# A change to a kernel

A Trainium2 kernel in raw Bass. Each change is traced through the code before it is run; then its result is given, and at the end why.

## The inputs

From the reference program:

~~~python
D_MODEL = 1024
BATCH = 1
SEQ = 512
DEPTH = 2
N_GROUPS = 4
GROUP_WIDTH = D_MODEL // N_GROUPS
D_MIX = N_GROUPS * GROUP_WIDTH
CONV_KERNEL = 31
MLA_HEADS = 4
MLA_NOPE = 64
MLA_ROPE = 32
MLA_V = GROUP_WIDTH // MLA_HEADS
MLA_Q_RANK = 192
MLA_KV_RANK = 128
DIFF_HEADS = 4
DIFF_HALF = GROUP_WIDTH // DIFF_HEADS // 2
DIFF_V = 2 * DIFF_HALF
POOL_WINDOWS = (2, 4, 8, 16)
POOL_GROUPS = len(POOL_WINDOWS)
POOL_CH = GROUP_WIDTH // POOL_GROUPS
REL_BUCKETS = 32
REL_MAX_DIST = 128
MEM_LEN = 256
XA_HEADS = 4
XA_HEAD_DIM = D_MODEL // XA_HEADS
D_FF = 2816
FFN_CONV = 3
QBLK = 128
ROPE_BASE = 10000.0
NEG_INF = -1e30
IN_SIZES = (2 * GROUP_WIDTH,
            MLA_Q_RANK, MLA_KV_RANK, MLA_ROPE,
            GROUP_WIDTH, GROUP_WIDTH, GROUP_WIDTH,
            GROUP_WIDTH)
D_IN = sum(IN_SIZES)
IN_SPLITS = tuple(int(s) for s in np.cumsum(IN_SIZES)[:-1])
kernel_name = 'hybrid_parallel_head_group_block'
~~~

The reference program's inputs, by name, type and shape:

~~~text
x: float32 [1, 512, 1024]
mem: float32 [1, 256, 1024]
positions: int32 [512]
rel_bias: float32 [32, 4]
norm_mix: float32 [2, 1024]
w_in: float32 [2, 1024, 1888]
w_out: float32 [2, 1024, 1024]
conv_dw: float32 [2, 31, 256]
conv_dw_b: float32 [2, 256]
conv_ln_g: float32 [2, 256]
conv_ln_b: float32 [2, 256]
conv_pw: float32 [2, 256, 256]
conv_pw_b: float32 [2, 256]
mla_q_norm: float32 [2, 192]
mla_w_uq: float32 [2, 192, 384]
mla_kv_norm: float32 [2, 128]
mla_w_ukv: float32 [2, 128, 512]
diff_lq1: float32 [2, 32]
diff_lk1: float32 [2, 32]
diff_lq2: float32 [2, 32]
diff_lk2: float32 [2, 32]
diff_subln: float32 [2, 64]
pool_w: float32 [2, 4, 64, 64]
pool_scale: float32 [2, 256]
norm_xa: float32 [2, 1024]
mem_norm: float32 [2, 1024]
xa_wq: float32 [2, 1024, 1024]
xa_wk: float32 [2, 1024, 1024]
xa_wv: float32 [2, 1024, 1024]
xa_wo: float32 [2, 1024, 1024]
norm_ffn: float32 [2, 1024]
ffn_up: float32 [2, 1024, 5632]
ffn_dw: float32 [2, 3, 5632]
ffn_dw_b: float32 [2, 5632]
ffn_down: float32 [2, 2816, 1024]
norm_final: float32 [1024]
~~~

## The kernel

This version passes the check below. Parts that the changes do not touch are left out, as marked.

~~~python
from contextlib import ExitStack
import math
import numpy as np
import concourse.bass as bass
from concourse import mybir
F32 = mybir.dt.float32
F32R = mybir.dt.float32r
BF16 = mybir.dt.bfloat16
I32 = mybir.dt.int32
ACT = mybir.ActivationFunctionType
ALU = mybir.AluOpType
AX = mybir.AxisListType
P = 128
D = 1024
S = 512
# ... lines 16 to 31 left out
N_IN, N_WK, N_WV, N_OUT, N_WQ, N_WO, N_UP = 0, 15, 23, 31, 39, 47, 55
# ... lines 33 to 36 left out
N_LAST = N_UP + GROUPS * N_GROUP
N_END = N_LAST + 2 * REST + KT
GROUP_TILES = [GROUP] * GROUPS + [REST]
VCOLS = {}
_n = 0
for _name, _w in (("g_next", 8), ("conv_b", 2), ("ln_g", 2), ("ln_b", 2), ("pw_b", 2), ("qn", 2),
                  ("kvn", 1), ("subln", 1), ("li", 1), ("one_li", 1), ("pscale", 2), ("g_xa", 8),
                  ("g_mem", 8), ("g_ffn", 8), ("dw", 2 * TAPS), ("lam", 4 * 32), ("ffn", 8 * FT)):
    VCOLS[_name] = _n
    _n += _w
NV = _n
CCOLS = {}
_n = 0
for _name, _w in (("ident", P), ("ones", P), ("bones", P), ("pair", P), ("invf", 1), ("phase", 1),
                  ("phase_rad", 1), ("sign", 1), ("tb", 1), ("invw", 2), ("inv16", 32), ("eps6", 1),
                  ("eps5", 1), ("rel", 4), ("relprev", 4),
                  ("keep", 1), ("ahead", 1), ("turn", 1), ("rel0", 1), ("g0", 8)):
    CCOLS[_name] = _n
    _n += _w
NCC = _n
SW_UQ0, SW_UQ1, SW_K, SW_V, SW_PW, SW_POOL, NSW = 0, 512, 1024, 1280, 1536, 2048, 2304
# ... lines 58 to 76 stand in the diff
    V_BEFORE[_name] = _same[-1] if _same else None
V_FREED = {owner: [n for n, o in V_USES if o == owner] for owner in ("dve", "act", "root")}
ROOTS = V_FREED["root"]
PAIR_ENDS = ("mla0", "mla1", "diff0", "diff1")
# ... lines 81 to 87 stand in the diff
STEPS = 38
def pair_step(n):
    return 2 * n + 5 + int(n % 4 == 0)
def tile_at(u):
    return 2 * (u // 8) + u % 2, u // 2 % 4, u % 2
PAIR_AT = {pair_step(n): n for n in range(16)}
class Steps:
    def __init__(self, eng, sem):
        self.eng, self.sem, self.base, self.n = eng, sem, 0, 0
    def __call__(self, ins):
        self.n += 1
        ins.then_inc(self.sem, 1)
        self.eng.wait_ge(self.sem, self.base + self.n)
    def enter(self, base):
        self.saved, self.base, self.n = self.n, base, 0
    def leave(self, per, times):
        assert self.n == per, (self.n, per)
        self.n, self.base = self.saved + per * times, 0
def block_program(nc, xT, memT, pos, const, vecs, small, w_first, w_main, w_up, w_down, w_last, out):
    with ExitStack() as ctx:
        sem_list = []
# ... lines 109 to 128 left out
        b_hi, bh_at = sb("b_hi", [P, KT, S], F32R)
        b_lo, bl_at = sb("b_lo", [P, KT, S], F32R)
# ... lines 131 to 200 left out
        psum = ctx.enter_context(nc.psum_tensor("psum", [P, 8, 512], F32))
# ... lines 202 to 214 left out
        v_full, v_dve, v_act = sem("v_full"), sem("v_freed_by_dve"), sem("v_freed_by_act")
# ... lines 216 to 218 left out
        root, root_inv = sem("root_of_stat"), sem("root_inverted")
# ... lines 220 to 230 left out
        ud_done = sem("pool_differences")
        y_hi, y_lo = sem("y_hi"), sem("y_lo")
# ... lines 233 to 252 left out
        with nc.Block() as block:
# ... lines 254 to 278 left out
            def _(act):
# ... lines 280 to 306 left out
                act.activation(mroot[:], SC[0][:, 0:M], ACT.Sqrt, bias=c("eps6"), scale=1.0 / D).then_inc(root, 1)
                evicts(4, 6)
                act.wait_ge(angles, 1)
                act.activation(rope[64:P, :], rtmp[64:P, :], ACT.Sin).then_inc(root, 1)
                evicts(6, 8)
            @block.gpsimd
            def _(pool):
# ... lines 314 to 339 left out
                step(pool.tensor_scalar(turns, turns, magic, None, ALU.subtract))
# ... lines 341 to 354 left out
                pool.wait_ge(root, 2)
                pool.tensor_scalar(rope[rows, :], rope[rows, :], col("sign"), None, ALU.mult).then_inc(pads, 1)
            @block.vector
            def _(dve):
# ... lines 359 to 362 left out
                step(dve.tensor_tensor(delta[:], c("rel", 0, 4), c("relprev", 0, 4), ALU.subtract))
# ... lines 364 to 373 left out
                step(dve.tensor_scalar(posf[:, S:S + P], posf[:, S:S + P], c("turn"), c("tb"), ALU.mult, ALU.subtract))
                dve.wait_ge(tab_hi, 1)
                dve.tensor_tensor(ll[:], lf[:], lh[:].bitcast(F32), ALU.subtract).then_inc(tab_lo, 1)
# ... lines 377 to 386 left out
                def lower_x(k):
                    dve.wait_ge(x_hi, k + 1)
                    at = bass.ds(k, 1)
                    dve.scalar_tensor_tensor(a_lo[:, at, :], x_sb[:, at, :], cst[:, bass.ds(k + CCOLS["g0"], 1)],
                                             a_hi[:, at, :].bitcast(F32), ALU.mult, ALU.subtract).then_inc(x_lo, 1)
# ... lines 392 to 401 left out
                dve.wait_ge(root, 1)
# ... lines 403 to 429 left out
        with nc.Fori(0, L) as layer:
            with nc.Block() as block:
                def loads(n, b):
                    return (n - b) * 8
                def g_free(eng, n, owner):
                    if owner == "act":
                        eng.wait_ge(g_act, n - 2 - N_WK + 1)
                    else:
                        eng.wait_ge(g_dve, g_dve_count(n - 2, owner))
                def g_dve_count(n, phase):
                    return n + 1 if phase == "in" else n + 1 - (N_OUT - N_WK)
                @block.sync
                def _(sp):
# ... lines 443 to 454 left out
                    for n in range(4, N_WK):
                        load(n, n % 2, w_main[layer, IN_ORDER[n]])
                    loads_of(N_WK, 10, w_main, src_base=N_WK)
                    def load_bias(u):
                        if u in (0, 1):
                            sp.wait_ge(acc_done, 2)
                        elif u == 2:
                            sp.wait_ge(v_full, V_AT["stat_kv"] + 1)
                        elif u == 3:
                            sp.wait_ge(g_dve, N_WK)
# ... lines 465 to 468 left out
                    for n in range(25, 35):
                        load(n, n % 2, w_main[layer, n])
                        for u in BIAS_AFTER.get(n, ()):
# ... lines 472 to 485 left out
                def _(pool):
# ... lines 487 to 490 left out
                    def window_sums(i):
                        pool.wait_ge(g_dve, 8 + i)
                        u = ud[:, i, :]
                        step(pool.tensor_tensor(psa[:, 0:526], u[:, 1:527], u[:, 0:526], ALU.add))
                        if i == 0:
                            step(pool.tensor_tensor(psb[64:P, 0:524], psa[64:P, 2:526], psa[64:P, 0:524], ALU.add))
                        else:
                            step(pool.tensor_tensor(psb[:, 0:524], psa[:, 2:526], psa[:, 0:524], ALU.add))
                            step(pool.tensor_tensor(psa[:, 0:520], psb[:, 4:524], psb[:, 0:520], ALU.add))
                            step(pool.tensor_tensor(psb[64:P, 0:512], psa[64:P, 8:520], psa[64:P, 0:512], ALU.add))
                    def window_differences(i):
                        u = ud[:, i, :]
                        if i == 0:
                            wins = ((slice(0, 64), psa, 14), (slice(64, P), psb, 12))
                        else:
                            wins = ((slice(0, 64), psa, 8), (slice(64, P), psb, 0))
                        for rows, win, o in wins:
                            inv16 = cst[rows, CCOLS["inv16"] + 16 * i:CCOLS["inv16"] + 16 * i + 16]
                            invw = cst[rows, CCOLS["invw"] + i:CCOLS["invw"] + i + 1]
                            pool.tensor_tensor(win[rows, o:o + 16], win[rows, o:o + 16], inv16, ALU.mult)
                            step(pool.tensor_scalar(win[rows, o + 16:o + S], win[rows, o + 16:o + S], invw, None,
                                                    ALU.mult))
                            pool.tensor_tensor(u[rows, PPAD:PPAD + S], win[rows, o:o + S], u[rows, PPAD:PPAD + S],
                                               ALU.subtract).then_inc(ud_done, 1)
                        pool.wait_ge(ud_done, 2 * i + 2)
                    def upper(n):
                        pool.wait_ge(w_load[n % 2], loads(n, n % 2))
                        pool.wait_ge(g_full, n - 1)
                        pool.wait_ge(w_hi, n)
                        pool.tensor_copy(wh[:, n % 2].rearrange("p k m -> p (k m)"), raw[:, n % 2, :]).then_inc(w_hi, 1)
                    def lower(n):
                        pool.wait_ge(w_hi, n + 1)
                        pool.wait_ge(w_lo, n)
                        pool.tensor_tensor(wl[:, n % 2].rearrange("p k m -> p (k m)"), raw[:, n % 2, :],
                                           wh[:, n % 2].rearrange("p k m -> p (k m)").bitcast(F32),
                                           ALU.subtract).then_inc(w_lo, 1)
                    def sum_squares(norm):
                        for k in range(KT):
                            n = norm * KT + k
                            pool.wait_ge(sq_in, n + 1)
                            if k == 0:
                                pool.tensor_copy(ssum[:], sqx[:, 0, :]).then_inc(ss_in, 1)
# ... lines 533 to 546 stand in the diff
                    sum_squares(1)
                    sum_squares(2)
                @block.scalar
                def _(act):
                    def hi(n, b=None, width=KT * P):
                        b = n % 2 if b is None else b
                        if not isinstance(n, int) or n >= 2:
                            act.wait_ge(w_load[b], loads(n, b))
                            act.wait_ge(g_full, n - 1)
                        act.activation(wh[:, b].rearrange("p k m -> p (k m)")[:, 0:width], raw[:, b, 0:width],
                                       ACT.Copy).then_inc(w_hi, 1)
                    def v_wait(name):
                        act.wait_ge(v_full, V_AT[name] + 1)
                        return V[V_BANK[name]]
                    def roots(name, eps, scale, cols=4):
                        act.activation(thin[:, ROOTS.index(name), 0:cols], v_wait(name)[:, 0:cols], ACT.Sqrt, bias=eps,
                                       scale=scale).then_inc(root, 1)
                    def row_of(name):
                        act.activation(rbc[:], v_wait(f"{name}_row"), ACT.Copy).then_inc(v_act, 1)
                    def split_x(i, norm, gain):
                        n = norm * KT + i
# ... lines 568 to 593 left out
                    ps = v_wait("kr")
                    act.activation(km[64:P, :, :], ps[64:P, :].rearrange("p (o s) -> p o s", o=1)
                                   .broadcast_to([64, 4, S]), ACT.Copy).then_inc(v_act, 1)
                    for h in range(4):
                        act.activation(km[0:64, h, :], v_wait(f"kn{h}")[0:64, :], ACT.Copy).then_inc(v_act, 1)
                    for i in range(2):
                        act.activation(vm[:, 2 * i:2 * i + 2, :], v_wait(f"vm{i}").rearrange("p (t f) -> p t f", t=2),
# ... lines 601 to 606 left out
                    def pair_used(n):
                        if n % 4 < 3:
                            act.wait_ge(pv_done, 3 * (n // 4) + n % 4 + 1)
                        else:
                            act.wait_ge(v_full, V_AT[PAIR_ENDS[n // 4]] + 1)
# ... lines 612 to 616 left out
                        act.wait_ge(t_full, u + 1)
                        if u >= 4:
                            pair_used(u // 2 - 2)
                        act.activation(ptr[:, u % 4], TR[u % 2].rearrange("p (k q) -> p k q", k=4),
                                       ACT.Copy).then_inc(t_free, 1)
                    for t in range(STEPS):
                        if t < 16:
                            exp_map(t)
                        elif t < 32:
                            exp_map(2 * t - 16)
                            exp_map(2 * t - 15)
                        if 1 <= t < 17:
                            scale_rows(t - 1)
                        if TURN_LAG <= t < 32 + TURN_LAG:
                            evict_pt(t - TURN_LAG)
                        if t == 2:
                            act.wait_ge(memf_in, 16)
                            for k in range(KT):
                                if k < KT - 1:
                                    act.wait_ge(a_used, k + 1)
                                else:
# ... lines 638 to 649 stand in the diff
                        if t == 10:
                            act.wait_ge(lam_in, 2)
                            act.activation(lam[:, 2:4], lam[:, 0:2], ACT.Exp).then_inc(lam_e, 1)
# ... lines 653 to 672 stand in the diff
                            i = t // 8 - 3
                            act.activation(sqx[:, 0, :], v_wait(f"diff{i}"), ACT.Square).then_inc(sub_sq, 1)
                            if i == 1:
                                act.wait_ge(y_lo, 1)
                            act.activation(sqx[:, 1, :], V[V_BANK[f"diff{i}"]], ACT.Copy).then_inc(v_act, 1)
                        if t in VX_AT:
                            g = VX_AT[t]
                            act.activation(vx[:, :, GW * g:GW * g + GW],
                                           v_wait(f"vx{g}").rearrange("p (m f) -> p m f", m=2), ACT.Copy).then_inc(v_act, 1)
                        if t in (29, 37):
                            i = t // 37
                            roots(f"sub{i}", c("eps5"), 1.0 / 64, 8)
                        if t in (32, 37):
                            i = int(t == 37)
                            act.wait_ge(v_dve, V_FREED["dve"].index(f"sub{i}_row") + 1)
                            act.activation(b_hi[:, 4 + i, :], sqx[:, 1, :], ACT.Copy).then_inc(y_hi, 1)
                        n = CHUNK_AT.get(t)
                        if n is not None and n + 2 not in POOL_HI:
# ... lines 691 to 698 stand in the diff
                            act.activation(kx[:, n - N_WK, :] if i < 0 else vxt[:, i % 2, :], G[n % 2][:, 0:M],
                                           ACT.Copy).then_inc(g_act, 1)
                    act.wait_ge(w_hi, N_OUT + 2)
                    for i in range(KT):
                        n = N_OUT + i
                        hi(n + 2)
                        act.wait_ge(g_dve, g_dve_count(n, "out"))
                        split_x(i, 0, v("g_xa", i))
                    hi(N_WQ + 2)
                    roots("stat_xa", c("eps6"), 1.0 / D)
                    row_of("stat_xa")
                    for n in range(N_WQ + 1, N_WO):
                        hi(n + 2)
                    for t in range(11):
                        if t < 8:
                            act.wait_ge(xmax, t + 1)
                            act.wait_ge(t_full, 32 + t - 3 if t >= 4 else 32)
                            for q in range(2):
                                k = 2 * t + q
                                act.activation(ering[:, t % 4, M * q:M * q + M], SC[t % 2][:, M * q:M * q + M], ACT.Exp,
                                               bias=xneg[:, k:k + 1], accum_out=sums[:, 48 + k:49 + k]).then_inc(e_done, 1)
                        if 2 <= t < 10:
                            u = t - 2
                            act.wait_ge(t_full, 32 + u + 1)
                            act.wait_ge(v_full, V_AT[("diff1", "diff1", "xo1", "xo3")[u // 2]] + 1)
                            act.activation(pt[u // 2 % 2][:, 0:2, M * (u % 2):M * (u % 2) + M],
                                           TR[u % 2].rearrange("p (k q) -> p k q", k=2), ACT.Copy).then_inc(t_free, 1)
                        if t >= 4 and t % 2 == 0:
                            for i in range(t - 4, t - 2):
                                act.activation(b_hi[:, i, :], v_wait(f"xo{i}"), ACT.Copy).then_inc(o_hi, 1)
# ... lines 729 to 733 left out
                    def out_hi(jj, f):
                        act.wait_ge(act_in, f + 1)
                        act.activation(b_hi[:, bass.ds(jj, 1), :], prod[:].rearrange("p (o s) -> p o s", o=1),
# ... lines 737 to 771 left out
                def _(dve):
                    step = Steps(dve, dve_steps)
                    def lo(n, b=None):
                        b = n % 2 if b is None else b
                        dve.wait_ge(w_hi, n + 1)
                        dve.tensor_tensor(wl[:, b].rearrange("p k m -> p (k m)"), raw[:, b, :],
                                          wh[:, b].rearrange("p k m -> p (k m)").bitcast(F32),
                                          ALU.subtract).then_inc(w_lo, 1)
                    def v_wait(name):
                        dve.wait_ge(v_full, V_AT[name] + 1)
                        return V[V_BANK[name]]
                    def own_v(name):
                        dve.wait_ge(v_dve, V_FREED["dve"].index(name) + 1)
                    def inverse(name, cols=4):
                        r = ROOTS.index(name)
                        dve.wait_ge(root, r + 1)
# ... lines 788 to 794 left out
                    lo(0)
                    lo(1)
# ... lines 797 to 801 left out
                    def convolve(count):
                        for _ in range(min(count, len(taps))):
                            i, j = taps.pop(0)
                            win, w = conv_in[:, i, j:j + S], v("dw", TAPS * i + j)
                            if j == 0:
                                step(dve.tensor_scalar(acc[:, i, :], win, w, v("conv_b", i), ALU.mult, ALU.add))
                            else:
                                ins = dve.scalar_tensor_tensor(acc[:, i, :], win, w, acc[:, i, :], ALU.mult, ALU.add)
                                if j < TAPS - 1:
                                    step(ins)
                                else:
                                    ins.then_inc(acc_done, 1)
                    def latents():
                        row = v_wait("stat_q_row")
                        for i, rows in enumerate((slice(0, P), slice(0, 64))):
                            g = vec[rows, VCOLS["qn"] + i:VCOLS["qn"] + i + 1]
                            ins = dve.scalar_tensor_tensor(cq[rows, i, :], cq[rows, i, :], g, row[rows, :],
                                                           ALU.mult, ALU.mult)
                            ins.then_inc(qkv_n if i == 0 else v_dve, 1)
                        dve.scalar_tensor_tensor(ckv[:], ckv[:], v("kvn"), v_wait("stat_kv_row"), ALU.mult,
                                                 ALU.mult).then_inc(v_dve, 1)
                        dve.tensor_tensor(cq[64:P, 1, :], cq[64:P, 1, :], rope[64:P, :], ALU.mult).then_inc(kr_in, 1)
                    for n in range(12):
                        if n == 0:
# ... lines 826 to 831 stand in the diff
                            dve.wait_ge(g_dve, n + 1)
                            dve.tensor_tensor(places[n], places[n], sqx[:, i, :], ALU.mult).then_inc(glu_done, 1)
                            dve.wait_ge(glu_done, i + 1)
                        if n == 2:
                            dve.wait_ge(pads, 2)
                            for i in range(2):
                                step(dve.tensor_tensor(lqk[:, i, :], v("lam", 64 * i, 32), v("lam", 64 * i + 32, 32),
                                                       ALU.mult))
                                dve.tensor_reduce(lam[:, i:i + 1], lqk[:, i, :], AX.X, ALU.add).then_inc(lam_in, 1)
                            step(dve.tensor_tensor(lam[:, 5:6], v("subln"), v("one_li"), ALU.mult))
                        if n == 8:
                            inverse("stat_q")
                            inverse("stat_kv")
# ... lines 845 to 854 stand in the diff
                                                 mins[:, m:m + 1]).then_inc(s_seen, 1)
                    for t in range(STEPS + 1):
                        if t < 16:
                            if t >= RING:
                                dve.wait_ge(t_full, t - RING + 1)
                            negatives(t, ering[:, t % RING, :], mask[:, tile_at(t)[1], :], C_MLA)
                        elif t < 32:
                            u = t - 16
                            dve.wait_ge(bias_in[u % 4], u // 4 * 16 + 16)
                            if u >= 4:
                                dve.wait_ge(t_full, 16 + u - 4 + 1)
                            for m in range(2):
                                k = 2 * u + m
                                negatives(16 + k, dring[:, k % 8, :], bias[u % 4], C_DIFF)
                        if 1 <= t < 17:
                            m = t - 1
                            dve.wait_ge(e_done, m + 1)
                            dve.reciprocal(rec[:, m:m + 1], sums[:, m:m + 1]).then_inc(rec_in, 1)
                        elif 17 <= t < 33:
                            u, k = t - 17, 2 * t - 18
                            e0, e1 = dring[:, 2 * u % 8, :], dring[:, (2 * u + 1) % 8, :]
                            dve.wait_ge(e_done, k + 2)
                            dve.reciprocal(rec[:, k:k + 2], sums[:, k:k + 2]).then_inc(rec_in, 1)
                            dve.wait_ge(rec_in, 16 + u + 1)
# ... lines 879 to 921 stand in the diff
                        if t in (30, 37):
                            inverse(f"sub{t // 37}", 8)
                        if t in (31, 37):
                            i = t // 37
                            row = v_wait(f"sub{i}_row")
                            dve.wait_ge(v_act, V_FREED["act"].index(f"diff{i}") + 1)
                            dve.scalar_tensor_tensor(sqx[:, 1, :], sqx[:, 1, :], lam[:, 5:6], row,
                                                     ALU.mult, ALU.mult).then_inc(v_dve, 1)
                        if t in (33, 38):
                            i = t // 38
                            dve.wait_ge(y_hi, Y_AT[f"diff{i}"])
                            dve.tensor_tensor(b_lo[:, 4 + i, :], sqx[:, 1, :], b_hi[:, 4 + i, :].bitcast(F32),
                                              ALU.subtract).then_inc(y_lo, 1)
# ... lines 935 to 940 stand in the diff
                        b = n % 2 if b is None else b
                        dve.wait_ge(g_full, n + 1)
                        at = bass.ds(i, 1)
                        dve.tensor_tensor(x_sb[:, at, :], x_sb[:, at, :], G[b].rearrange("p (o s) -> p o s", o=1),
                                          ALU.add).then_inc(g_dve, 1)
                    def split_x(i, norm, gain):
                        dve.wait_ge(x_hi, norm * KT + i + 1)
                        dve.scalar_tensor_tensor(a_lo[:, i, :], x_sb[:, i, :], gain, a_hi[:, i, :].bitcast(F32),
                                                 ALU.mult, ALU.subtract).then_inc(x_lo, 1)
                    for i in range(KT):
                        residual(i, N_OUT + i)
                        lo(N_OUT + i + 2)
                        split_x(i, 0, v("g_xa", i))
                    for i in range(KT):
                        n = N_WQ + i
                        lo(n + 2)
                        if i == 0:
                            inverse("stat_xa")
                            row_in("stat_xa")
                        dve.wait_ge(g_full, n + 1)
                        dve.scalar_tensor_tensor(qx[:, i, :], G[n % 2], C_XA, rbc[:], ALU.mult, ALU.mult).then_inc(g_dve, 1)
                    for t in range(11):
# ... lines 963 to 973 left out
                        if t >= 4 and t % 2 == 0:
                            for i in range(t - 4, t - 2):
                                dve.wait_ge(o_hi, i + 1)
                                dve.tensor_tensor(b_lo[:, i, :], v_wait(f"xo{i}"), b_hi[:, i, :].bitcast(F32),
                                                  ALU.subtract).then_inc(v_dve, 1)
                    for i in range(KT):
                        residual(i, N_WO + i)
                        lo(N_WO + i + 2)
                        split_x(i, 1, v("g_ffn", i))
                    def out_lo(jj, f):
                        dve.wait_ge(act_hi, f + 1)
                        at = bass.ds(jj, 1)
                        dve.tensor_tensor(b_lo[:, at, :], prod[:].rearrange("p (o s) -> p o s", o=1),
                                          b_hi[:, at, :].bitcast(F32), ALU.subtract).then_inc(act_lo, 1)
                    def up_pair(n, jj, f, first=False, tail=True):
                        step(dve.tensor_copy(fvec[:], vec[:, bass.ds(f * 8 + VCOLS["ffn"], 8)]))
                        for s in range(2):
# ... lines 991 to 995 left out
                            lo(n + s + 2, (N_UP + s) % 2)
# ... lines 997 to 1007 left out
                    for g in range(GROUPS + 1):
# ... lines 1009 to 1016 left out
                        if g < GROUPS:
                            n = base + 2 * tiles
                            for s in range(2):
                                residual(s, n + s)
                                lo(n + s + 2)
                            with dve.Fori(1, KT // 2) as j:
                                for s in range(2):
                                    residual(j * 2 + s, j * 2 + n + s, (N_UP + s) % 2)
                                    lo(j * 2 + n + s + 2, (N_UP + s) % 2)
                    for i in range(KT):
                        n = N_END - KT + i
                        residual(i, n)
                        if i < KT - 2:
                            lo(n + 2)
                        split_x(i, 2, v("g_next", i))
                @block.tensor
                def _(pe):
# ... lines 1034 to 1060 left out
                    def bank(name, first=True):
                        if first and V_BEFORE[name]:
                            before, owner = V_USES[V_AT[V_BEFORE[name]]]
                            freed = {"dve": v_dve, "act": v_act, "root": root}[owner]
# ... lines 1065 to 1107 left out
                    pe.wait_ge(v_dve, V_FREED["dve"].index("stat_q_row") + 1)
# ... lines 1109 to 1111 left out
                    pe.wait_ge(v_dve, V_FREED["dve"].index("stat_kv_row") + 1)
# ... lines 1113 to 1121 left out
                    def bank_seen(m):
                        if m >= 2:
                            pe.wait_ge(s_seen, m - 1)
# ... lines 1125 to 1140 left out
                            for place in range(2):
                                h = 2 * (n // 4 % 2) + place
                                last = pe.matmul(ps[64 * place:64 * place + 64, qb * P:qb * P + P],
                                                 vals[:, kb, 64 * h:64 * h + 64],
                                                 ptr[:, 2 * (n % 2) + place, kb, :], start=(kb == 0), stop=(kb == 3))
                        last.then_inc(pv_done if qb < 3 else v_full, 1)
                    def y_ready(k):
                        name = Y_ORDER[k]
                        if name.startswith("diff"):
                            pe.wait_ge(y_lo, Y_AT[name] - 6)
                        else:
                            pe.wait_ge(v_dve, V_FREED["dve"].index(name) + 1)
                    pe.wait_ge(v_act, V_FREED["act"].index("kn3") + 1)
                    pe.wait_ge(v_dve, V_FREED["dve"].index("uq3") + 1)
                    for t in range(STEPS):
                        if t < 16:
                            h, qb, _ = tile_at(t)
                            bank_seen(t)
                            pe.matmul(SC[t % 2], qm(h)[:, qb * P:qb * P + P], km[:, h, :], start=True,
                                      stop=True).then_inc(s_full, 1)
                        elif t < 32:
# ... lines 1162 to 1192 stand in the diff
                            pe.wait_ge(g_act, 8 + 2 * g + 2)
                            ps = bank(f"vx{g}")
                            for m in range(2):
                                for k in range(2):
# ... lines 1197 to 1204 stand in the diff
                        if t in (29, 37):
                            i = t // 37
                            pe.wait_ge(sub_sq, i + 1)
                            sums_of(f"sub{i}", (sqx[:, 0, :], c("bones", 0, P)[:, 0:P:64]))
                        if t == 31:
                            row_of("sub0", 2)
                        if t in PAIR_AT:
                            weighted_pair(PAIR_AT[t])
                        n = CHUNK_AT.get(t)
                        if n is not None:
                            if n < N_WK:
                                gemm(n, n % 2, a_hi, a_lo, free="in", used=a_used if n == N_WK - 1 else None)
                            else:
                                gemm(n, n % 2, memh, meml, M, "in" if n < N_WK + 2 else "act",
                                     ready=(lambda i: pe.wait_ge(m_lo, i + 1)) if n == N_WK else None)
                        if t == 34:
                            gemm(N_OUT, 1, b_hi, b_lo, free="act", tiles=Y_TILES[0:3], ready=y_ready, end=False)
                        if t == 35:
                            gemm(N_OUT, 1, b_hi, b_lo, tiles=Y_TILES[3:6], ready=y_ready, begin=False, end=False)
                        if t == 36:
                            gemm(N_OUT, 1, b_hi, b_lo, tiles=Y_TILES[6:7], ready=y_ready, begin=False, end=False)
                    gemm(N_OUT + 1, 0, b_hi, b_lo, free="act", tiles=Y_TILES[0:4], end=False)
                    row_of("sub1", 2)
                    gemm(N_OUT + 1, 0, b_hi, b_lo, tiles=Y_TILES[4:7], begin=False, end=False)
                    gemm(N_OUT, 1, b_hi, b_lo, tiles=Y_TILES[7:], ready=y_ready, begin=False)
                    gemm(N_OUT + 1, 0, b_hi, b_lo, tiles=Y_TILES[7:], begin=False)
                    gemms(N_OUT, KT, b_hi, b_lo, S, "out", lead=2)
# ... lines 1232 to 1269 left out
                    gemm(N_WO, 1, b_hi, b_lo, free="wo",
                         ready=lambda i: pe.wait_ge(v_dve, V_FREED["dve"].index(f"xo{i}") + 1))
                    gemm(N_WO + 1, 0, b_hi, b_lo, free="wo")
                    gemms(N_WO, KT, b_hi, b_lo, S, "wo", lead=2)
                    for g in range(GROUPS + 1):
# ... lines 1275 to 1283 left out
                        def down(s, part, begin=False, end=False):
                            gemm(n + s, 1 - s, b_hi, b_lo, free="down" if begin else None, tiles=part,
# ... lines 1286 to 1290 left out
                        gemms(base + 2 * tiles, KT, b_hi, b_lo, S, "down", tiles=range(tiles), lead=2)
            nc.all_engine_barrier(sems_to_clear=all_sems)
        with nc.Block() as block:
# ... lines 1294 to 1297 left out
            def _(act):
                act.wait_ge(v_full, 1)
                act.activation(rtmp[:], V[0], ACT.Sqrt, bias=c("eps6"), scale=1.0 / D).then_inc(root, 1)
            @block.vector
            def _(dve):
                dve.wait_ge(root, 1)
# ... lines 1304 to 1320 left out
def _layout(inputs):
    f = {k: np.asarray(a) for k, a in inputs.items()}
# ... lines 1323 to 1412 left out
def kernel(**inputs):
# ... lines 1414 to 1417 left out
    for name, a in _layout(inputs).items():
# ... lines 1419 to 1426 left out
~~~

## The check

Each version is built for the chip and then run in the instruction-level simulator with its race detector on. The run must end, and the outputs must be finite and agree with the reference within bounds. A version can fail by a data race, a semaphore race, a deadlock, NaN or inf, wrong values, a read of memory that it has not written, or a refusal by the build. The simulator fills memory that was never written with NaN and refuses most reads of bytes that still belong to an earlier tile. The race detector takes semaphore waits and drains, with what follows from them, as order. Queue order serves between TensorE's matmuls and transposes, except in the row-tile case below; on another engine it does not order a compute instruction's write after an earlier compute instruction's read, whatever the distance. It also counts as data races, when nothing orders them, two engines on one PSUM bank and 32-partition quadrant, reads included; two matmuls from different row tiles of one tiling mode into one bank and quadrant; and two Pool instructions in which different Q7 cores both read or both write the same 16 partitions, the cores being counted from each operand's start partition. A wait on an engine's compute instruction covers its earlier compute instructions. Most reads of SBUF or PSUM bytes last written under another tensor's name are refused, padding included.

## Change 1, to the kernel above

~~~diff
--- before.py
+++ after.py
@@ -58,19 +58,19 @@
 V_USES = ([("stat_mix", "root"), ("stat_mix_row", "act"), ("stat_q", "root"), ("stat_kv", "root"),
            ("stat_q_row", "dve"), ("stat_kv_row", "dve"), ("kr", "act"), ("uq0", "dve"),
            ("uq1", "dve"), ("uq2", "dve"), ("uq3", "dve")] + [(f"kn{h}", "act") for h in range(4)] +
-          [("vm0", "act"), ("vm1", "act"), ("ln_mean", "dve"), ("pool0", "dve"), ("ln_var", "root"),
-           ("ln_var_row", "dve"), ("pool1", "dve"), ("mla0", "dve"), ("vc0", "act"), ("vc1", "act"),
-           ("pw0", "dve"), ("pw1", "dve"), ("vx0", "act"), ("mla1", "dve"), ("vx1", "act"), ("diff0", "act"),
-           ("vx2", "act"), ("sub0", "root"), ("sub0_row", "dve"), ("diff1", "act"), ("vx3", "act"),
+          [("vm0", "act"), ("vm1", "act"), ("pool0", "dve"), ("pool1", "dve"), ("vc0", "act"), ("vc1", "act"),
+           ("mla0", "dve"), ("ln_mean", "dve"), ("ln_var", "root"), ("ln_var_row", "dve"), ("vx0", "act"),
+           ("mla1", "dve"), ("vx1", "act"), ("pw0", "dve"), ("pw1", "dve"), ("diff0", "act"), ("vx2", "act"),
+           ("sub0", "root"), ("sub0_row", "dve"), ("diff1", "act"), ("vx3", "act"),
            ("sub1", "root"), ("sub1_row", "dve"), ("stat_xa", "root"), ("stat_xa_row", "act")] +
           [(f"xo{i}", "dve") for i in range(8)] + [("stat_ffn", "root"), ("stat_ffn_row", "act")])
-Y_ORDER = {6: "pool0", 7: "pool1", 2: "mla0", 0: "pw0", 1: "pw1", 3: "mla1", 4: "diff0", 5: "diff1"}
+Y_ORDER = {6: "pool0", 7: "pool1", 2: "mla0", 3: "mla1", 0: "pw0", 1: "pw1", 4: "diff0", 5: "diff1"}
 Y_TILES = list(Y_ORDER)
 Y_AT = {name: i + 1 for i, name in enumerate(Y_ORDER.values())}
 V_AT = {name: i for i, (name, _) in enumerate(V_USES)}
 V_BANK = {name: i % 2 for name, i in V_AT.items()}
 V_BANK.update({name: int(name in ("mla0", "mla1", "diff0", "diff1"))
-               for name, i in V_AT.items() if V_AT["ln_mean"] <= i <= V_AT["sub1_row"]})
+               for name, i in V_AT.items() if V_AT["pool0"] <= i <= V_AT["sub1_row"]})
 V_BEFORE = {}
 for _name, _at in V_AT.items():
     _same = [b for b in V_AT if V_BANK[b] == V_BANK[_name] and V_AT[b] < _at]
@@ -81,7 +81,7 @@
 IN_ORDER = [0, 1, 2, 3, 4, 5, 6, 13, 14, 7, 8, 9, 10, 11, 12]
 CHUNK_AT = {t: 12 + i for i, t in enumerate((0, 1, 2, 3, 4, 5, 6, 7, 9, 11, 13, 15, 17, 19, 21, 23, 26, 29, 32))}
 VX_AT = {19: 0, 22: 1, 28: 2, 36: 3}
-POOL_LO = range(2, N_OUT + 2)
+POOL_LO = range(N_WK, N_OUT + 2)
 POOL_HI = range(25, N_OUT + 2)
 BIAS_AFTER = {25: (2, 3, 0, 1), 27: (4,), 28: (5, 6), 29: (7, 8), 30: (9, 10), 31: (11, 12, 13), 32: (14, 15)}
 TURN_LAG = 3
@@ -533,14 +533,13 @@
                             else:
                                 pool.wait_ge(ss_in, n)
                                 pool.tensor_tensor(ssum[:], ssum[:], sqx[:, k % 2, :], ALU.add).then_inc(ss_in, 1)
+                    for i in range(2):
+                        window_sums(i)
+                        window_differences(i)
                     for n in POOL_LO:
                         if n in POOL_HI:
                             upper(n)
                         lower(n)
-                        if n in (10, 12):
-                            window_sums(n // 2 - 5)
-                        if n in (11, 13):
-                            window_differences(n // 2 - 5)
                     sum_squares(0)
                     pool.wait_ge(g_full, N_WO + 1)
                     pool.memset(up[:, :, 0:2], 0.0).then_inc(up_pads, 1)
@@ -638,12 +637,12 @@
                                     act.wait_ge(g_full, N_WK)
                                 act.activation(memh[:, k, :], memf[:, k, :], ACT.Copy,
                                                scale=v("g_mem", k)).then_inc(m_hi, 1)
-                        if t in (5, 11):
-                            i = t // 11
+                        if t in (1, 3):
+                            i = t // 2
                             act.activation(b_hi[:, 6 + i, :], v_wait(f"pool{i}"), ACT.Copy,
                                            scale=v("pscale", i)).then_inc(y_hi, 1)
-                        if t in (13, 14):
-                            i = t - 13
+                        if t in (6, 8):
+                            i = t // 2 - 3
                             act.activation(vc[:, :, P * i:P * i + P],
                                            v_wait(f"vc{i}").rearrange("p (t f) -> p t f", t=4),
                                            ACT.Copy).then_inc(v_act, 1)
@@ -653,20 +652,20 @@
                         if t in (12, 20):
                             i = t // 8 - 1
                             act.activation(b_hi[:, 2 + i, :], v_wait(f"mla{i}"), ACT.Copy).then_inc(y_hi, 1)
-                        if t == 5:
+                        if t == 13:
                             act.wait_ge(v_dve, V_FREED["dve"].index("ln_mean") + 1)
                             for i in range(2):
                                 act.activation(sqx[:, i, :], acc[:, i, :], ACT.Square).then_inc(cent_sq, 1)
-                        if t == 7:
+                        if t == 15:
                             roots("ln_var", c("eps5"), 1.0 / GW)
-                        if t == 11:
+                        if t == 20:
                             act.wait_ge(cn, 1)
                             act.wait_ge(v_dve, V_FREED["dve"].index("ln_var_row") + 1)
                             for i in range(2):
                                 act.activation(sqx[:, i, :], sqx[:, i, :], ACT.Silu, bias=v("ln_b", i),
                                                scale=v("ln_g", i)).then_inc(silu, 1)
-                        if t in (15, 17):
-                            i = (t - 15) // 2
+                        if t in (23, 25):
+                            i = (t - 23) // 2
                             act.activation(b_hi[:, i, :], v_wait(f"pw{i}"), ACT.Identity,
                                            bias=v("pw_b", i)).then_inc(y_hi, 1)
                         if t in (28, 36):
@@ -691,8 +690,6 @@
                             hi(n + 2)
                         if n is not None and n >= N_WK:
                             act.wait_ge(g_full, n + 1)
-                            if n == N_WK + 4:
-                                act.wait_ge(ud_done, 4)
                             i = n - N_WV
                             if i >= 2:
                                 act.wait_ge(v_full, V_AT[f"vx{i // 2 - 1}"] + 1)
@@ -826,6 +823,7 @@
                             inverse("stat_mix")
                             row_in("stat_mix")
                         scaled(n, places[n])
+                        lo(n + 2)
                         if n in (1, 3):
                             i = n // 2
                             dve.wait_ge(gate_out, i + 1)
@@ -845,10 +843,10 @@
                         if n == 9:
                             latents()
                         if n >= 2:
-                            convolve({2: 3, 3: 3, 9: 2}.get(n, 5))
+                            convolve(3 if 4 <= n < 8 else 2 if n != 9 else 0)
                     for h in range(4):
                         dve.tensor_tensor(qm(h), v_wait(f"uq{h}"), rope[:], ALU.mult).then_inc(v_dve, 1)
-                        convolve(3)
+                        convolve(2)
                     def negatives(m, dst, add, scale):
                         dve.wait_ge(s_full, m + 1)
                         dve.tensor_tensor_reduce(dst, SC[m % 2], add, -scale, 3e38, ALU.add, ALU.min,
@@ -879,43 +877,43 @@
                             step(dve.tensor_scalar(e1, e1, rec[:, k + 1:k + 2], lam[:, 4:5], ALU.mult, ALU.mult))
                             dve.scalar_tensor_tensor(e0, e0, rec[:, k:k + 1], e1, ALU.mult,
                                                      ALU.add).then_inc(p_ready, 1)
-                        if t < 2:
-                            convolve(4)
+                        if t != 2:
+                            convolve(3)
                         if t == 2:
                             for k in range(KT):
                                 dve.wait_ge(m_hi, k + 1)
                                 dve.scalar_tensor_tensor(meml[:, k, :], memf[:, k, :], v("g_mem", k),
                                                          memh[:, k, :].bitcast(F32), ALU.mult,
                                                          ALU.subtract).then_inc(m_lo, 1)
-                        if t in (6, 12):
-                            i = t // 12
+                        if t in (2, 4):
+                            i = t // 2 - 1
                             dve.wait_ge(y_hi, Y_AT[f"pool{i}"])
                             dve.scalar_tensor_tensor(b_lo[:, 6 + i, :], v_wait(f"pool{i}"), v("pscale", i),
                                                      b_hi[:, 6 + i, :].bitcast(F32), ALU.mult, ALU.subtract).then_inc(v_dve, 1)
-                        if t == 4:
+                        if t in (13, 21):
+                            i = t // 8 - 1
+                            dve.wait_ge(y_hi, Y_AT[f"mla{i}"])
+                            dve.tensor_tensor(b_lo[:, 2 + i, :], v_wait(f"mla{i}"), b_hi[:, 2 + i, :].bitcast(F32),
+                                              ALU.subtract).then_inc(v_dve, 1)
+                        if t == 13:
                             ps = v_wait("ln_mean")
                             dve.wait_ge(acc_done, 2)
                             for i in range(2):
                                 dve.scalar_tensor_tensor(acc[:, i, :], ps, -1.0 / GW, acc[:, i, :],
                                                          ALU.mult, ALU.add).then_inc(cent if i == 0 else v_dve, 1)
                             own_v("ln_mean")
-                        if t in (13, 21):
-                            i = t // 8 - 1
-                            dve.wait_ge(y_hi, Y_AT[f"mla{i}"])
-                            dve.tensor_tensor(b_lo[:, 2 + i, :], v_wait(f"mla{i}"), b_hi[:, 2 + i, :].bitcast(F32),
-                                              ALU.subtract).then_inc(v_dve, 1)
                         if t == 14:
                             dve.wait_ge(lam_e, 1)
                             step(dve.scalar_tensor_tensor(lam[:, 4:5], lam[:, 3:4], v("li"), lam[:, 2:3],
                                                           ALU.subtract, ALU.subtract))
-                        if t == 8:
+                        if t == 16:
                             inverse("ln_var")
-                        if t == 10:
+                        if t == 18:
                             row = v_wait("ln_var_row")
                             for i in range(2):
                                 dve.tensor_tensor(sqx[:, i, :], acc[:, i, :], row, ALU.mult).then_inc((cn, v_dve)[i], 1)
-                        if t in (16, 18):
-                            i = t // 2 - 8
+                        if t in (24, 26):
+                            i = t // 2 - 12
                             dve.wait_ge(y_hi, Y_AT[f"pw{i}"])
                             dve.scalar_tensor_tensor(b_lo[:, i, :], v_wait(f"pw{i}"), v("pw_b", i),
                                                      b_hi[:, i, :].bitcast(F32), ALU.add, ALU.subtract).then_inc(v_dve, 1)
@@ -935,6 +933,8 @@
                         n = CHUNK_AT.get(t)
                         if n is not None and n < N_WK:
                             scaled(n, places[n])
+                            if n + 2 not in POOL_LO:
+                                lo(n + 2)
                     dve.wait_ge(w_lo, N_OUT + 2)
                     assert not taps
                     def residual(i, n, b=None):
@@ -1162,31 +1162,31 @@
                             h, qb, _ = tile_at(t - 16)
                             if t == 16:
                                 pe.wait_ge(g_dve, 13)
-                            bank_seen(2 * t - 15)
                             for m in range(2):
+                                bank_seen(2 * t - 16 + m)
                                 rows = slice(64 * (h % 2) + 32 * m, 64 * (h % 2) + 32 * m + 32)
                                 pe.matmul(SC[m], qk[rows, h // 2, qb * P:qb * P + P], qk[rows, 2 + h // 2, :],
                                           start=True, stop=True).then_inc(s_full, 1)
                         if TURN_LAG <= t < 32 + TURN_LAG:
                             turn(t - TURN_LAG)
-                        if t in (5, 11):
-                            i = t // 11
+                        if t in (1, 3):
+                            i = t // 2
                             pe.wait_ge(ud_done, 2 * i + 2)
                             product(f"pool{i}", (sw[:, SW_POOL + P * i:SW_POOL + P * i + P], ud[:, i, PPAD:]))
-                        if t in (13, 14):
-                            i = t - 13
+                        if t in (6, 8):
+                            i = t // 2 - 3
                             pe.wait_ge(g_dve, 14 + i)
                             ps = bank(f"vc{i}")
                             for kb in range(4):
                                 last = pe.transpose(ps[:, P * kb:P * kb + P], vct[:, i, kb * P:kb * P + P], ident)
                             last.then_inc(v_full, 1)
-                        if t == 3:
+                        if t == 12:
                             pe.wait_ge(acc_done, 2)
                             product("ln_mean", (ones, acc[:, 0, :]), (ones, acc[:, 1, :]))
-                        if t == 7:
+                        if t == 15:
                             pe.wait_ge(cent_sq, 2)
                             sums_of("ln_var", (sqx[:, 0, :], one), (sqx[:, 1, :], one))
-                        if t == 9:
+                        if t == 17:
                             row_of("ln_var")
                         if t in VX_AT:
                             g = VX_AT[t]
@@ -1197,8 +1197,8 @@
                                     last = pe.transpose(ps[:, GW * m + P * k:GW * m + P * k + P],
                                                         vxt[:, k, P * m:P * m + P], ident)
                             last.then_inc(v_full, 1)
-                        if t in (15, 17):
-                            i = (t - 15) // 2
+                        if t in (23, 25):
+                            i = (t - 23) // 2
                             pe.wait_ge(silu, 2)
                             product(f"pw{i}", *[(sw[:, SW_PW + GW * k + P * i:SW_PW + GW * k + P * i + P],
                                                  sqx[:, k, :]) for k in range(2)])
~~~

### Trace

1. Hunks in diff order.
 - V_USES, Y_ORDER and V_BANK range: order, parity and counts of v_full, v_dve, v_act, root, y_hi.
 - POOL_LO starts at N_WK=15 instead of 2: w_lo producers.
 - Pool: both windows run before its lowers; psa, psb, ud.
 - ACT: pool evictions at t=1,3; vc at 6,8; LayerNorm at 13,15,20; pw at 23,25; the `ud_done` wait before chunk N_WK+4 is removed.
 - DVE: `lo(n + 2)` after `scaled`; new convolve counts; moved pool, mla, ln and pw blocks.
 - PE: `bank_seen` per m; moved products and transposes.

2. Does the PE issue order match the new V_USES? pair_step gives group ends at n=3,7,11,15 → t=11,19,27,35. PE order: pool0 t1, pool1 t3, vc0 t6, vc1 t8, mla0 t11, ln_mean t12, ln_var t15, ln_var_row t17, vx0 t19 (before the pair in that step), mla1 t19, vx1 t22, pw0 t23, pw1 t25, diff0 t27, vx2 t28, sub0 t29, sub0_row t31, diff1 t35, vx3 t36, sub1 t37, sub1_row. That is the list at indices 17 to 37, so each `V_AT[name] + 1` names the right v_full value.

3. Do the release counters match? DVE order: uq0..3, pool0 t2, pool1 t4, mla0 then ln_mean at t13, ln_var_row t18, mla1 t21, pw0 t24, pw1 t26, sub0_row t31. It matches that stretch of `V_FREED["dve"]`. At t=13 the mla block was moved above ln_mean, as the list needs. ACT: vc0, vc1, vx0, vx1, then at t=28 diff0 before vx2, at t=36 diff1 before vx3. Matches. Roots keep the order ln_var, sub0, sub1.

4. Banks: pool0 (17) to sub1_row (37) use bank 0 except the four pair ends. vm1 is index 16, bank 0, and precedes pool0; vm0 (15), bank 1, precedes mla0. stat_xa (38) returns to bank 0 after sub1_row. V_BEFORE then supplies a release for each reuse. ln_mean follows vc1 (ACT t8), vx0 follows ln_var_row (DVE t18), pw0 follows vx1 (ACT t22), pw1 follows pw0 (DVE t24), vx2 follows pw1 (DVE t26). All are released in an earlier step.

5. y_hi values: Y_AT is pool0 1, pool1 2, mla0 3, mla1 4, pw0 5, pw1 6, diff0 7, diff1 8. ACT increments at t=1,3,12,20,23,25,32,37, the same order. `Y_AT[name] - 6` gives y_lo 1 and 2 for diff0 and diff1. At t=34 and 35 the first six tiles have been finished since DVE t=26; diff0's y_lo comes from DVE t=33, before PE t=36. No cycle.

6. Do the convolution taps run out in time? TAPS=31 for two halves gives 62. In the input loop: n=2,3 give 4; n=4..7 give 12; n=8,10,11 give 6; total 22. Heads give 8, total 30. Steps t=0,1,3..11 are eleven calls of 3, so the remaining 32 finish at t=11. PE waits acc_done 2 at t=12. `assert not taps` holds. SP waits for acc_done after load 25, before load 26; hi(26) is wanted at t=17, so that does not close a loop.

7. w_lo: DVE makes lo(0), lo(1), then lo(2)..lo(13) for n=0..11, and lo(14) at t=0, since 14 is not in range(15, N_OUT+2). At t=1, n=13 would be 15, excluded. Pool lower(15) waits `w_lo` 15 and w_hi 16. One contiguous series with an ordered handover; no increment is doubled. `dve.wait_ge(w_lo, N_OUT + 2)` orders the later handback.

8. Is wl free when DVE writes lo(n+2)? It waits w_hi n+3, whose ACT copy waited `g_full, n + 1`, meaning gemm n ended. For Pool's 15: hi(15) waited g_full 14, gemm 13. Closed transitively. Could DVE block on hi(14)? ACT t=0 reaches it after exp_map(0), which DVE's negatives at t=0 serves earlier; gemm 12 ends PE t=0. The ACT input-loop lines are left out; DVE has already posted g_dve n+1 before it waits.

9. Pool windows: `g_dve, 8 + i` waits for positions 7 and 8 in IN_ORDER, chunks 13 and 14. window_sums(1) overwrites psa after `ud_done, 2`. Cross-core order inside is from step waits; the Trainium skill's GPSIMD page says consecutive Pool instructions are no barrier between cores, yet the unstepped pairs touch disjoint columns of the same rows, or different rows. Pool's lower(15) comes after `ud_done` 4 is waited. Chunk 15 is needed at PE t=3, and windows depend only on the input loop.

10. Removed `act.wait_ge(ud_done, 4)` guarded kx[:,4], chunk 19, ACT t=7. Does anything replace it? ACT t=3 runs `v_wait("pool1")`; PE issued that product after `pe.wait_ge(ud_done, 4)`. So Pool's psa and psb accesses and PE's read of ud precede kx[:,4]. Closed.

11. t=2 cycle check: DVE first does meml, waiting m_hi 8; ACT's last memh waits g_full 15, gemm 14 at PE t=2; that needs w_lo 15 from DVE t=0. Then DVE b_lo pool0 waits y_hi 1 from ACT t=1. PE t=3 needs pool0 released by DVE t=2. gemm(15) at PE t=3 waits m_lo, already posted by DVE t=2. No loop.

12. LayerNorm: ACT squares wait for v_dve ln_mean (DVE t13); PE ln_var t15; ACT root t15; DVE inverse t16; PE row t17; DVE normalises sqx t18 after ln_var_row, so PE's reads are past; Silu t20 waits cn and ln_var_row; pw t23 waits silu 2. ACT overwrites sqx[:,0] at t=28 after v_wait("pw1") at t=25. PE t=25 waits on DVE t=24, whose scores come from PE t=24. Closed.

13. `bank_seen(2 * t - 16 + m)`: at t=16, m=0 waits s_seen 15 and m=1 waits 16. Each releases its own SC[m] score bank; t=31 gives 45 and 46. The row tiles differ, but SC[0] and SC[1] are different banks, as the PSUM rule asks.

14. Address aliasing: could b_hi[:,6], now written at ACT t=1, cover memf, still read at t=2? Could acc, now read until DVE t=18, lie under vxt (first written t=15) or dring (t=16)? The address lines are left out, so this cannot be settled. conv_in is not shown in b_hi; the acc_done wait guards bias buffers 0 and 1 instead. vc is written earlier, at t=6, with the same limit.

15. Weighing: every printed counter, bank and dependency order agrees, with paired edits at each move. The riskiest new access on the printed lines is kx[:,4] over the Pool scratch, closed by `v_wait(f"pool{i}")` at t=3. What remains is an overlap in unseen addresses, which could show as a race or as a refused read. The forecast is a pass.

Verdict before the run: it passes the check (chance of passing: 77 in 100).

### Result

The version passed the check. It also gave the right result on a Trainium2 chip.

## Why change 1 passed

A near version failed with a data race:

~~~text
PsumBankConflict: PSUM bank conflict (core 0): PE WRITE(psum) and the earlier Activation READ(psum) both use PSUM bank 7, partitions 0-31, and nothing orders them: the earlier instruction is Activation instruction #131 and engine PE is only synchronized with Activation instructions through #130.
Prior Instruction I-2072 : ACT Activation wait:S[v_full]>=22 out=[dt.float32r@b_hi_52_set+1024:[[4096, 128], [1, 512]]] in=[dt.float32@psum_set+3584:[[4096, 128], [1, 512]], 0, 1, 0] func=ActivationFunctionType.Copy  update:S[y_hi]++1
[cut]
~~~

From that version to this one:

~~~diff
--- before.py
+++ after.py
@@ -891,4 +891,9 @@
                             dve.scalar_tensor_tensor(b_lo[:, 6 + i, :], v_wait(f"pool{i}"), v("pscale", i),
                                                      b_hi[:, 6 + i, :].bitcast(F32), ALU.mult, ALU.subtract).then_inc(v_dve, 1)
+                        if t in (13, 21):
+                            i = t // 8 - 1
+                            dve.wait_ge(y_hi, Y_AT[f"mla{i}"])
+                            dve.tensor_tensor(b_lo[:, 2 + i, :], v_wait(f"mla{i}"), b_hi[:, 2 + i, :].bitcast(F32),
+                                              ALU.subtract).then_inc(v_dve, 1)
                         if t == 13:
                             ps = v_wait("ln_mean")
@@ -898,9 +903,4 @@
                                                          ALU.mult, ALU.add).then_inc(cent if i == 0 else v_dve, 1)
                             own_v("ln_mean")
-                        if t in (13, 21):
-                            i = t // 8 - 1
-                            dve.wait_ge(y_hi, Y_AT[f"mla{i}"])
-                            dve.tensor_tensor(b_lo[:, 2 + i, :], v_wait(f"mla{i}"), b_hi[:, 2 + i, :].bitcast(F32),
-                                              ALU.subtract).then_inc(v_dve, 1)
                         if t == 14:
                             dve.wait_ge(lam_e, 1)
~~~

DVE releases banks by count, so its order must follow `V_FREED["dve"]`. The new `V_USES` puts mla0 (index 21) before ln_mean (22). After stat_q_row, stat_kv_row, uq0 to uq3, pool0 and pool1, `v_dve` stands at 8, so mla0 is release 9 and ln_mean 10. At t=13 both blocks run, and this version puts mla0 first. Its `dve.wait_ge(y_hi, Y_AT[f"mla{i}"])` waits for ACT's read of mla0 before release 9.

mla1 is the next user of that bank. Its first pair is n=4, at PE step 14, well before its `v_full` increment at step 19.

In the near version the ln_mean block came first, so its increment became the ninth, without the `y_hi` wait. The message fits: ACT waits `v_full` >= 22 (mla0), reads psum+3584 (7 x 512, bank 7) and writes b_hi+1024 (slice 2). The PE write is likely mla1's first matmul; the message does not name it. The rule of two engines on one bank and quadrant comes from the check and the PSUM page. By the code, that order would also leave `own_v("ln_mean")` waiting for 10 with 9 posted; this is not run beyond the reported race.

The trace in hindsight. Step 3 decided it: "the mla block was moved above ln_mean, as the list needs". Step 4 gave the general release rule but did not trace mla1's first write at step 14, the place where the near version broke.

Step 6 is false in "hi(26) is wanted at t=17": 26 lies in `POOL_HI`, so Pool's `upper(26)` does that work and ACT skips it.

Step 14's address doubts rested on left-out lines; the pass settles them for the checker. Steps 8 and 10 also leaned on unseen code or addresses. The correct chip run supports the values, not the absence of every race.

To carry over. When a change reorders bank uses released through one counting semaphore, check the releasing engine's order within each step, and measure the next user of the bank from its first matmul, not from its completion increment.
